# A change to a kernel

A Trainium2 kernel in Tile for eight cores. Each change is traced through the code before it is run; then its result is given, and at the end why.

## The inputs

From the reference program:

~~~python
D_MODEL = 1024
BATCH = 1
SEQ = 1024
DEPTH = 1
CHUNK = 64
BLOCK_Q = 128
SB_HEADS = 8
SB_HEAD_DIM = 64
SB_WIDTH = SB_HEADS * SB_HEAD_DIM
DIFF_HEADS = 4
DIFF_HEAD_DIM = 64
DIFF_WIDTH = DIFF_HEADS * 2 * DIFF_HEAD_DIM
REL_BUCKETS = 32
REL_MAX_DIST = 128
D_FF = 4 * D_MODEL
N_BRANCHES = 2
IN_COLS = 3 * SB_WIDTH + 3 * DIFF_WIDTH + N_BRANCHES * D_MODEL
NORM_EPS = 1e-6
kernel_name = "hybrid_stickbreak_diffattn_block"
_drawn_inputs = setup_float32
def setup_float32(seed: int = 0) -> dict:
    key = jax.random.key(0)
    ks = jax.random.split(key, 20)
    f32 = jnp.float32
    def w(k, shape, fan_in):
        return jax.random.normal(k, shape, f32) * (fan_in ** -0.5)
    def gain(k, shape):
        return 1.0 + 0.02 * jax.random.normal(k, shape, f32)
    return {
        "x": jax.random.normal(ks[0], (BATCH, SEQ, D_MODEL), f32),
        "w_in": w(ks[1], (DEPTH, D_MODEL, IN_COLS), D_MODEL),
        "w_sb_out": w(ks[2], (DEPTH, SB_WIDTH, D_MODEL), SB_WIDTH),
        "w_diff_out": w(ks[3], (DEPTH, DIFF_WIDTH, D_MODEL), DIFF_WIDTH),
        "w_o": w(ks[4], (DEPTH, D_MODEL, D_MODEL), D_MODEL),
        "lambda_q1": 0.1 * jax.random.normal(ks[5], (DEPTH, DIFF_HEAD_DIM), f32),
        "lambda_k1": 0.1 * jax.random.normal(ks[6], (DEPTH, DIFF_HEAD_DIM), f32),
        "lambda_q2": 0.1 * jax.random.normal(ks[7], (DEPTH, DIFF_HEAD_DIM), f32),
        "lambda_k2": 0.1 * jax.random.normal(ks[8], (DEPTH, DIFF_HEAD_DIM), f32),
        "w_subln": gain(ks[9], (DEPTH, 2 * DIFF_HEAD_DIM)),
        "rel_bias": 0.5 * jax.random.normal(ks[10], (REL_BUCKETS, DIFF_HEADS), f32),
        "g_pre_mix": gain(ks[11], (DEPTH, D_MODEL)),
        "g_post_mix": gain(ks[12], (DEPTH, D_MODEL)),
        "g_pre_mlp": gain(ks[13], (DEPTH, D_MODEL)),
        "g_post_mlp": gain(ks[14], (DEPTH, D_MODEL)),
        "w_up": w(ks[15], (DEPTH, D_MODEL, D_FF), D_MODEL),
        "w_down": w(ks[16], (DEPTH, D_FF, D_MODEL), D_FF),
    }
def setup_float32(seed=0):
    import zlib
    import numpy as np
    out = dict(_drawn_inputs(seed))
    spreads = {}
    factors = {'lambda_q1': 64.0,
     'w_subln': 4.401,
     'g_post_mix': 10.551,
     'g_pre_mlp': 12.679,
     'g_post_mlp': 18.233}
    for name, (base, spread) in spreads.items():
        noise = np.random.default_rng([zlib.crc32(name.encode()), seed]).standard_normal(out[name].shape)
        drawn = base * np.exp(spread * noise) if base else spread * noise
        out[name] = __import__('jax').numpy.asarray(drawn.astype(out[name].dtype))
    for name, factor in factors.items():
        out[name] = (out[name] * factor).astype(out[name].dtype)
    return out
def setup_inputs():
    return {k: jnp.asarray(v).astype(jnp.bfloat16) for k, v in setup_float32(0).items()}
~~~

## The kernel

This version passes the check below.

~~~python
import contextlib
import concourse.bass as bass
import concourse.tile as tile
from concourse import mybir
from concourse.libnrt import PhysicalAddress
from concourse.replica_groups import get_dma_mask_from_physical, logical_to_physical_core_id
F32 = mybir.dt.float32
BF = mybir.dt.bfloat16
AF = mybir.ActivationFunctionType
OP = mybir.AluOpType
AX = mybir.AxisListType
POOL = mybir.EngineType.Pool
ALL = [list(range(8))]
EPS = 1e-6
STARTS = [0, 1, 2, 3, 4, 5, 6, 7, 8, 12, 16, 23, 32, 46, 64, 91]
def input_shard_spec():
    return {
        "x": (None, ("core_a", "core_b", "hbm"), None),
        "rel_bias": (None, ("core_a", "core_b")),
        "w_up": (None, None, "hbm"),
        "w_down": (None, "hbm", None),
    }
def route(arm, rank):
    phys = logical_to_physical_core_id(int(arm.logical) - int(arm.logical) % 8 + rank)
    pa = PhysicalAddress.from_phys(phys)
    mask = get_dma_mask_from_physical(arm.pa.phys, phys)
    return dict(pid=pa.pnc, routing_id=pa.rid, dma_engine_mask=mask), bin(mask).count("1")
def kernel(tc, ins, outs):
    nc = tc.nc
    out = outs[0]
    x = ins["x"]
    w_in = ins["w_in"]
    pe, act, dve, pool = nc.tensor, nc.scalar, nc.vector, nc.gpsimd
    act.preload_act_table_set("natural_log_exp_and_others")
    st = contextlib.ExitStack()
    with st:
        cst = st.enter_context(tc.sbuf_pool(name="cst", bufs=1))
        sm = st.enter_context(tc.sbuf_pool(name="sm", bufs=2))
        early = contextlib.ExitStack()
        wk = early.enter_context(tc.sbuf_pool(name="wk", bufs=2))
        ps = st.enter_context(tc.psum_pool(name="ps", bufs=1))
        dram = st.enter_context(tc.tile_pool(name="dram", bufs=1, space=bass.MemoryType.DRAM))
        def bank(shape, dt, name):
            return ps.tile(shape, dt, name=name, tag="bank", bufs=7)
        ident = cst.tile([128, 128], BF, name="ident")
        pool.memset(ident[:], 1.0)
        pool.affine_select(ident[:], ident[:], pattern=[[1, 128]], compare_op=OP.is_equal, fill=0.0, base=0, channel_multiplier=-1)
        identf = cst.tile([128, 128], F32, name="identf")
        onesf = cst.tile([128, 128], F32, name="onesf")
        dve.memset(onesf[:], 1.0)
        epsc = cst.tile([128, 1], F32, name="epsc")
        dve.memset(epsc[:], EPS)
        xown = cst.tile([128, 1024], BF, name="xown")
        nc.sync.dma_start(out=xown[:], in_=x[0, :, :])
        gcol = cst.tile([17, 128], BF, name="gcol")
        nc.sync.dma_start(out=gcol[0:8, :], in_=ins["g_pre_mix"][0, :].rearrange("(k p) -> k p", p=128))
        nc.sync.dma_start(out=gcol[8:16, :], in_=ins["g_pre_mlp"][0, :].rearrange("(k p) -> k p", p=128))
        nc.sync.dma_start(out=gcol[16:17, :], in_=ins["w_subln"][0:1, :])
        pid = nc.partition_id()
        wA = cst.tile([128, 8, 128], BF, name="wA")
        wB = cst.tile([128, 8, 128], BF, name="wB")
        wV = cst.tile([128, 8, 128], BF, name="wV")
        def wcols(off, n):
            return w_in[0, :, bass.ds(off, n)].rearrange("(k p) n -> p k n", p=128)
        nc.sync.dma_start(out=wA[:, :, 0:64], in_=wcols(pid * 64, 64))
        nc.sync.dma_start(out=wA[:, :, 64:128], in_=wcols(pid * 64 + 1536, 64))
        nc.sync.dma_start(out=wB[:, :, 0:64], in_=wcols(pid * 64 + 512, 64))
        nc.sync.dma_start(out=wB[:, :, 64:128], in_=wcols(pid * 64 + 2048, 64))
        tab0 = cst.tile([1, 32], BF, name="tab0")
        nc.sync.dma_start(out=tab0[:], in_=ins["rel_bias"][:, 0:1].rearrange("b o -> o b"))
        wsb = cst.tile([128, 4, 1024], BF, name="wsb")
        wG = cst.tile([128, 8, 2048], BF, name="wG", tag="wG")
        wdf = cst.tile([128, 4, 1024], BF, name="wdf")
        wo = cst.tile([128, 8, 1024], BF, name="wo")
        wup = cst.tile([128, 8, 2048], BF, name="wup")
        gpostB = cst.tile([128, 1024], BF, name="gpostB")
        gpmB = cst.tile([128, 1024], BF, name="gpmB")
        lams = []
        for n in ("lambda_q1", "lambda_k1", "lambda_q2", "lambda_k2"):
            lt = cst.tile([128, 64], BF, name="l_" + n)
            lams.append((lt, ins[n][0:1, :].to_broadcast([128, 64])))
        queue = []
        paced = []
        def sync_dep(a, b):
            tc.add_manual_dep(a.ins, b.ins.name, mybir.DependencyInfo(mybir.DependencyClass.Sync, mybir.DependencyReason.DATA), reason="pace")
        def pload(dst, src, first=None):
            d = nc.sync.dma_start(out=dst, in_=src)
            if first is not None:
                sync_dep(d, first)
            if paced:
                tc.add_manual_dep(d.ins, paced[-1].ins.name, mybir.DependencyInfo(mybir.DependencyClass.NoSync, mybir.DependencyReason.DATA), reason="order")
            if len(paced) >= 3:
                sync_dep(d, paced[-3])
            paced.append(d)
            return d
        def load_rest(first):
            pload(wV[:, :, 0:64], wcols(pid * 64 + 1024, 64), first)
            pload(wV[:, :, 64:128], wcols(pid * 64 + 2560, 64))
            for k in range(8):
                pload(wG[:, k, :], w_in[0, 128 * k:128 * k + 128, 3072:5120])
            for k in range(2):
                pload(wsb[:, 2 * k:2 * k + 2, :], ins["w_sb_out"][0, 256 * k:256 * k + 256, :].rearrange("(k p) n -> p k n", p=128))
            for lt, src in lams:
                pload(lt[:], src)
            for k in range(2):
                pload(wdf[:, 2 * k:2 * k + 2, :], ins["w_diff_out"][0, 256 * k:256 * k + 256, :].rearrange("(k p) n -> p k n", p=128))
            for k in range(4):
                pload(wo[:, 2 * k:2 * k + 2, :], ins["w_o"][0, 256 * k:256 * k + 256, :].rearrange("(k p) n -> p k n", p=128))
            pload(gpostB[:], ins["g_post_mix"][0:1, :].to_broadcast([128, 1024]))
            for k in range(2):
                pload(wup[:, k, :], ins["w_up"][0, 128 * k:128 * k + 128, :])
        ntri = cst.tile([128, 128], BF, name="ntri")
        pool.memset(ntri[:], -1.0)
        pool.affine_select(ntri[:], ntri[:], pattern=[[-1, 128]], compare_op=OP.is_ge, fill=0.0, base=0, channel_multiplier=1)
        nones = cst.tile([128, 128], BF, name="nones")
        pool.memset(nones[:], -1.0)
        cap = cst.tile([128, 128], BF, name="cap")
        pool.memset(cap[:], 3.0e38)
        pool.affine_select(cap[:], cap[:], pattern=[[1, 128]], compare_op=OP.is_gt, fill=0.0, base=0, channel_multiplier=-1)
        hTs = [cst.tile([128, 8, 4, 128], BF, name="hT%d" % i, tag="hT%d" % i) for i in range(2)]
        zb = cst.tile([128, 512], BF, name="zb")
        dve.memset(zb[:], 0.0)
        def warm(n):
            wb = bank([128, 512], F32, "wb")
            for _ in range(n):
                pe.matmul(wb[:], lhsT=zb[:, 0:128], rhs=zb[:], start=True, stop=True)
        qTs = cst.tile([128, 1024], BF, name="qTs")
        qTd = cst.tile([128, 1024], BF, name="qTd")
        dve.memset(qTs[64:128, :], 0.0)
        dve.memset(qTd[0:64, :], 0.0)
        kT = cst.tile([128, 1024], BF, name="kT")
        V = cst.tile([128, 3, 8, 64], BF, name="V")
        lcum = cst.tile([128, 1024], BF, name="lcum")
        dve.memset(lcum[:], 0.0)
        yps = ps.tile([128, 8, 64], F32, name="yps", tag="acc", bufs=1)
        def rms_rstd(ss, scale, name, bias=None, w=1):
            r = sm.tile([128, w], F32, name=name)
            act.activation(r[:], ss, AF.Ln, scale=scale, bias=epsc[:] if bias is None else bias)
            act.activation(r[:], r[:], AF.Exp, scale=-0.5)
            return r
        PEe, ACTe, DVEe = (mybir.EngineType.PE, mybir.EngineType.Activation, mybir.EngineType.DVE)
        order = contextlib.ExitStack()
        order.enter_context(tc.manual_schedule(engines={PEe, ACTe, DVEe}))
        dve.tensor_copy(identf[:], ident[:])
        ss = sm.tile([128, 1], F32, name="ss")
        warm(5)
        junk = wk.tile([128, 1024], BF, name="P", bufs=3)
        act.activation(junk[:], xown[:], AF.Square, accum_out=ss[:])
        r = rms_rstd(ss[:], 1.0 / 1024, "rstd")
        pt = [bank([128, n, 128], BF, "pt") for n in (4, 4)]
        gps = bank([128, 32], BF, "gps")
        for k in range(8):
            pe.transpose(pt[k // 4][:, k % 4, :], xown[:, 128 * k:128 * k + 128], ident[:])
            if k == 2:
                pe.transpose(gps[:, 0:17], gcol[:], ident[0:17, 0:17])
        gT = cst.tile([128, 17], BF, name="gT")
        dve.tensor_copy(gT[:], gps[:, 0:17])
        gTf = cst.tile([128, 16], F32, name="gTf")
        dve.tensor_copy(gTf[:], gps[:, 0:16])
        subw = cst.tile([128, 1], F32, name="subw")
        xg = cst.tile([128, 8, 128], BF, name="xg")
        dve.tensor_tensor(xg[:, 0:4, :], pt[0][:], gT[:, 0:4].unsqueeze(2).to_broadcast([128, 4, 128]), OP.mult)
        for k in range(4, 8):
            act.activation(xg[:, k, :], pt[1][:, k - 4, :], AF.Copy, scale=gTf[:, k:k + 1])
        rall = cst.tile([128, 8, 132], F32, name="rall")
        pay = cst.tile([128, 132], F32, name="pay")
        dve.memset(pay[:, 128:132], 0.0)
        hown = cst.tile([128, 8, 128], BF, name="hown")
        with tc.collective(replica_groups=ALL, shared_outs=[hTs[0][:], hTs[1][:], rall[:]], sems=3, stream="h") as cc:
            incs = []
            for i in range(2):
                incs.append(cc.remote_dma_broadcast_einops(hTs[i][:].rearrange("p r k c -> p r (k c)"), xg[:, 4 * i:4 * i + 4, :].rearrange("p k c -> p (k c)"), remote_sem=cc.sems[i], repeat="R p f -> S p R f"))
            sem2 = cc.sems[2]
            dg = cst.tile([128, 128], F32, name="dg")
            dve.tensor_scalar(dg[:], identf[:], r[:], None, OP.mult)
            prs = bank([128, 128], F32, "prs")
            pe.matmul(prs[:], lhsT=onesf[:], rhs=dg[:], start=True, stop=True)
            warm(14)
            dve.tensor_copy(pay[:, 0:128], prs[:])
            dve.tensor_copy(pay[:, 128:129], r[:])
            inc2 = cc.remote_dma_broadcast_einops(rall[:], pay[:], remote_sem=sem2, repeat="R p f -> S p R f")
            dve.tensor_tensor(hown[:], xg[:], pay[:, 0:128].unsqueeze(1).to_broadcast([128, 8, 128]), OP.mult)
            dve.tensor_scalar(subw[:], gT[:, 16:17], 0.8, None, OP.mult)
            tab = cst.tile([1, 32], F32, name="tab")
            tabf = cst.tile([1, 32], F32, name="tabf")
            dve.tensor_copy(tabf[:], tab0[:])
            dve.tensor_scalar(tab[:], tabf[:], tabf[0:1, 15:16], None, OP.subtract)
            gvec = cst.tile([1, 384], BF, name="gvec")
            dve.memset(gvec[:], 0.0)
            for b in range(16):
                lo = STARTS[b]
                hi = STARTS[b + 1] - 1 if b < 15 else 255
                if b < 15:
                    dve.tensor_copy(gvec[0:1, 255 - hi:255 - lo + 1], tab[0:1, b:b + 1].to_broadcast([1, hi - lo + 1]))
                lo2, hi2 = max(lo, 1), min(hi, 63)
                if hi2 >= lo2:
                    dve.tensor_copy(gvec[0:1, 255 + lo2:255 + hi2 + 1], tab[0:1, 16 + b:17 + b].to_broadcast([1, hi2 - lo2 + 1]))
            gd = dram.tile([1, 384], BF, name="gd")
            nc.gpsimd.dma_start(out=gd[:], in_=gvec[:])
            brev = cst.tile([128, 256], BF, name="brev")
            gap = gd[:]
            nc.gpsimd.dma_start(out=brev[:], in_=bass.AP(gap.tensor, gap.offset, [[1, 128], [1, 256]]))
            pool.memset(brev[64:128, 192:256], -1.0e30)
            jrev = cst.tile([128, 128], BF, name="jrev")
            pool.memset(jrev[:], 1.0)
            pool.affine_select(jrev[:], jrev[:], pattern=[[1, 128]], compare_op=OP.is_equal, fill=0.0, base=-127, channel_multiplier=1)
            for i in range(2):
                cc.wait_inc(cc.sems[i], incs[i], acquire=[hTs[i][:]])
            cc.wait_inc(sem2, inc2, acquire=[rall[:]])
        last = {}
        PRI = {
            ('qk', 0): 0.17, ('v', 0): 0.1, ('g', 0): 0.95, ('qk', 1): 0.11, ('v', 1): 0.27, ('g', 1): 1.16,
            ('qk', 2): 0.08, ('v', 2): 0.1, ('g', 2): 1.29, ('qk', 3): 0.01, ('v', 3): 0.1, ('g', 3): 1.66,
            ('df', 0): 0.73, ('sb', 0, 0): 0.74, ('sb', 0, 1): 0.56, ('df', 1): 0.66, ('sb', 1, 0): 0.04, ('sb', 1, 1): 0.23,
            ('df', 2): 0.96, ('sb', 2, 0): 0.14, ('sb', 2, 1): 0.05, ('df', 3): 0.71, ('sb', 3, 0): -0.1, ('sb', 3, 1): 0.04,
            ('df', 4): 0.56, ('sb', 4, 0): 3.14, ('sb', 4, 1): 0.08, ('df', 5): 0.51, ('sb', 5, 0): 0.22, ('sb', 5, 1): 0.09,
            ('df', 6): 0.04, ('sb', 6, 0): 0.08, ('sb', 6, 1): 0.06, ('df', 7): 0.31, ('sb', 7, 0): 1.87, ('sb', 7, 1): 0.02,
            'lam': 1.1, 'so': 1.19, 'm': 3.49, 'vx': 4.55, 'lc': 0.14,
        }
        ALLOW = {"bank": 7, "sb": 6, "df": 3}
        FREE = {"pe": 0.0, "act": 0.0, "dve": 0.0}
        slots = {r: [0.0] * n for r, n in ALLOW.items()}
        done = {}
        units = []
        last = {}
        def op(eng, cost, need=(), alloc=None, free=None, sets=(), lat=0.25):
            return dict(eng=eng, cost=cost, need=need, alloc=alloc or {}, free=free or {}, sets=sets, lat=lat)
        def add(name, gen, t=0.0):
            units.append([PRI.get(name, 0.0), gen, next(gen), t])
        def run_units():
            while units:
                best = None
                for u in units:
                    o = u[2]
                    if any(k not in done for k in o["need"]) or any(len(slots[r]) < n for r, n in o["alloc"].items()):
                        continue
                    t = max([u[3], FREE.get(o["eng"], 0.0)] + [done[k] for k in o["need"]])
                    for r, n in o["alloc"].items():
                        t = max(t, sorted(slots[r])[n - 1])
                    key = t + u[0]
                    if best is None or key < best[0]:
                        best = (key, t, u)
                assert best is not None, [u[2] for u in units]
                _, t, u = best
                o = u[2]
                for r, n in o["alloc"].items():
                    slots[r] = sorted(slots[r])[n:]
                end = t + o["cost"]
                if o["eng"] in FREE:
                    FREE[o["eng"]] = end
                for r, n in o["free"].items():
                    slots[r] += [end + 0.2] * n
                for k in o["sets"]:
                    done[k] = end + o["lat"]
                try:
                    u[2] = next(u[1])
                    u[3] = end + (0.08 if u[2]["eng"] == o["eng"] else o["lat"])
                except StopIteration:
                    units.remove(u)
        PC = 0.0005
        def AC(n):
            return 0.07 + 0.00083 * n
        def DC(n):
            return 0.08 + 0.00104 * n
        def u_qk(p):
            c0 = 256 * p
            for i in range(4):
                half = i // 2
                yield op("pe", 1024 * PC, alloc={"bank": 1} if i == 0 else None, need=[("h", half)])
                if i == 0:
                    pab = bank([128, 512], F32, "pab")
                wt, cc0 = (wB, 256) if i % 2 else (wA, 0)
                for k in range(4):
                    last.setdefault("pe", pe.matmul(pab[:, cc0:cc0 + 256], lhsT=wt[:, 4 * half + k, :], rhs=hTs[half][:, 2 * p:2 * p + 2, k, :], start=(i == 0 and k == 0), stop=(half == 1 and k == 3), skip_group_check=True))
            pq = pab[:, 0:256].rearrange("p (t c) -> p t c", t=2)
            pk = pab[:, 256:512].rearrange("p (t c) -> p t c", t=2)
            rs = rall[:, 2 * p:2 * p + 2, 0:128]
            def v2(tile_, lo):
                return tile_[lo:lo + 64, c0:c0 + 256].rearrange("p (t c) -> p t c", t=2)
            yield op("dve", DC(256), sets=[("q", 2 * p), ("q", 2 * p + 1)])
            dve.scalar_tensor_tensor(v2(qTs, 0), pq[0:64], 0.125, rs[0:64], OP.mult, OP.mult)
            yield op("dve", DC(256), sets=[("k", 2 * p), ("k", 2 * p + 1)])
            dve.tensor_tensor(kT[:, c0:c0 + 256].rearrange("p (t c) -> p t c", t=2), pk, rs, OP.mult)
            yield op("dve", DC(256), sets=[("qd", 2 * p), ("qd", 2 * p + 1)], free={"bank": 1})
            dve.scalar_tensor_tensor(v2(qTd, 64), pq[64:128], 0.125, rs[64:128], OP.mult, OP.mult)
        def u_v(p):
            for i in range(4):
                half, u = i // 2, i % 2
                yield op("pe", 512 * PC, alloc={"bank": 1} if i == 0 else None, need=[("wV",), ("h", half)])
                if i == 0:
                    pv = bank([128, 2, 128], F32, "pv")
                for k in range(4):
                    pe.matmul(pv[:, u, :], lhsT=hTs[half][:, 2 * p + u, k, :], rhs=wV[:, 4 * half + k, :], start=(i == 0 and k == 0), stop=(half == 1 and k == 3), skip_group_check=True)
            for u in range(2):
                t = 2 * p + u
                yield op("act", AC(128), sets=[("v", t)], free={"bank": 1} if u else None)
                act.activation(V[:, 0:2, t, :], pv[:, u, :].rearrange("p (a d) -> p a d", a=2), AF.Copy, scale=rall[:, t, 128:129])
        def u_vx():
            yield op("none", 4.0, need=[("v", t) for t in range(8)], sets=[("vd",)])
            with tc.collective(replica_groups=ALL, shared_outs=[V[:, 2]], sems=1, stream="v") as cc:
                (sem,) = cc.sems
                for arm in tc.SwitchCoreId([POOL], n=128):
                    to, n = route(arm, (int(arm.logical) % 8) ^ 1)
                    cc.remote_dma(V[:, 2], V[:, 1], remote_sem=sem, **to)
                cc.wait_inc(sem, 16, acquire=[V[:, 2]])
        def u_lcum(j, c, L, lo, hi):
            n = hi - lo
            need = [("o1", j, c)] + ([("lc", j + 1, c)] if j < 4 * c + 3 else [])
            yield op("dve", 0.07 + 0.00055 * n, need=need, sets=[("lc", j, c)])
            dve.tensor_tensor(lcum[:, lo:hi], lcum[:, lo:hi], L[:, :n], OP.add)
        def u_stick(j, c):
            lo, hi = max(128 * j, 512 * c), 512 * c + 512
            n = hi - lo
            qn = [("q", t) for t in range(lo // 128, hi // 128)]
            yield op("pe", n * PC, need=[("k", j)] + qn, alloc={"bank": 1, "sb": 1})
            z = bank([128, 512], F32, "z")
            pe.matmul(z[:, :n], lhsT=kT[:, 128 * j:128 * j + 128], rhs=qTs[:, lo:hi], start=True, stop=True)
            yield op("act", AC(n))
            e = wk.tile([128, 512], F32, name="e", bufs=6)
            act.activation(e[:, :n], z[:, :n], AF.Exp)
            yield op("act", AC(n), sets=[("ln", j, c)])
            last["ln"] = act.activation(e[:, :n], e[:, :n], AF.Ln, bias=1.0)
            yield op("dve", DC(n))
            L = wk.tile([128, 512], BF, name="L", bufs=6)
            dve.scalar_tensor_tensor(L[:, :n], z[:, :n], 20.0, e[:, :n], OP.max, OP.min)
            diag = lo == 128 * j
            if diag:
                yield op("dve", 0.14)
                dve.tensor_tensor(L[:, 0:128], L[:, 0:128], cap[:], OP.min)
            yield op("pe", n * PC)
            pe.matmul(z[:, :n], lhsT=ntri[:], rhs=L[:, :n], start=False, stop=True, skip_group_check=True)
            if j < 4 * c + 3:
                yield op("pe", n * PC, need=[("lc", j + 1, c)], sets=[("o1", j, c)])
                pe.matmul(z[:, :n], lhsT=nones[:], rhs=lcum[:, lo:hi], start=False, stop=True, skip_group_check=True)
            else:
                done[("o1", j, c)] = 0.0
            if j > 0:
                add("lc", u_lcum(j, c, L, lo, hi), FREE["pe"])
            yield op("act", AC(n), free={"bank": 1})
            w = wk.tile([128, 512], BF, name="w", bufs=6)
            act.activation(w[:, :n], z[:, :n], AF.Exp)
            if diag:
                yield op("dve", 0.14)
                dve.tensor_tensor(w[:, 0:128], w[:, 0:128], cap[:], OP.min)
            first = (j, c) == (7, 1)
            yield op("pe", n // 128 * 64 * PC, need=[("v", j)] + ([] if first else [("pv", 7, 1)]), sets=[("pv", j, c)], free={"sb": 1})
            for a in range(n // 128):
                t = lo // 128 + a
                pe.matmul(yps[:, t, :], lhsT=w[:, 128 * a:128 * a + 128], rhs=V[:, 0, j, :], start=first, stop=(j == 0), skip_group_check=True)
        dsend = cst.tile([128, 8, 128], BF, name="dsend")
        def u_diff(t):
            nk = 128 * (t + 1)
            cks = [(a, min(a + 512, nk)) for a in range(0, nk, 512)]
            nc_ = len(cks)
            ss_ = []
            for i, (a, b) in enumerate(cks):
                yield op("pe", (b - a + 128) * PC, need=[("qd", t), ("bias",)] + [("k", j) for j in range(a // 128, b // 128)] + ([("s", t + 1)] if t < 7 else []), alloc={"bank": 1, "df": 1} if i == 0 else {"bank": 1}, sets=[("s", t)] if i == nc_ - 1 else [])
                s_ = bank([128, 512], F32, "s_")
                ss_.append(s_)
                pe.matmul(s_[:, :b - a], lhsT=qTd[:, 128 * t:128 * t + 128], rhs=kT[:, a:b], start=True, stop=True)
                for o in range(2):
                    kt = t - 1 + o
                    if a <= 128 * kt < b:
                        pe.matmul(s_[:, 128 * kt - a:128 * kt - a + 128], lhsT=jrev[:], rhs=brev[:, 128 * o:128 * o + 128], start=False, stop=True, skip_group_check=True)
            nm = sm.tile([128, 2], F32, name="nm", bufs=4)
            for i, (a, b) in enumerate(cks):
                yield op("dve", DC(b - a))
                dve.tensor_reduce(nm[:, i:i + 1], ss_[i][:, :b - a], AX.X, OP.max, negate=True)
            if nc_ == 2:
                yield op("dve", 0.1)
                dve.tensor_tensor(nm[:, 0:1], nm[:, 0:1], nm[:, 1:2], OP.min)
            P = wk.tile([128, 1024], BF, name="P", bufs=3)
            l = sm.tile([128, 2], F32, name="l", bufs=4)
            for i, (a, b) in enumerate(cks):
                yield op("act", AC(b - a) + 0.1, free={"bank": 1})
                act.activation(P[:, a:b], ss_[i][:, :b - a], AF.Exp, bias=nm[:, 0:1], accum_out=l[:, i:i + 1])
            yield op("pe", nk * PC, alloc={"bank": 1})
            tp = bank([128, 8, 128], BF, "tp")
            for j in range(t + 1):
                pe.transpose(tp[:, j, :], P[:, 128 * j:128 * j + 128], ident[:])
            h = (t + 2) // 2
            PT = wk.tile([128, 8, 128], BF, name="PT", bufs=3)
            yield op("dve", 0.08 + 0.07 * (t + 1), free={"bank": 1})
            dve.tensor_copy(PT[:, 0:t + 1, :], tp[:, 0:t + 1, :])
            yield op("pe", nk * PC, need=[("vd",)], alloc={"bank": 1})
            o_ = bank([128, 128], F32, "o_")
            for j in range(t + 1):
                pe.matmul(o_[:], lhsT=PT[:, j, :], rhs=V[:, 1:3, j, :], start=(j == 0), stop=(j == t))
            yield op("dve", 0.5, free={"bank": 1, "df": 1}, sets=[("d", t)])
            rl = sm.tile([128, 1], F32, name="rl", bufs=4)
            if nc_ == 2:
                dve.tensor_tensor(l[:, 0:1], l[:, 0:1], l[:, 1:2], OP.add)
            dve.reciprocal(rl[:], l[:, 0:1])
            dve.tensor_scalar(dsend[:, t, :], o_[:], rl[:], None, OP.mult)
        sg = cst.tile([128, 16, 128], BF, name="sg")
        def u_gate(g):
            for m in range(4):
                yield op("pe", 1024 * PC, need=[("wG",)], alloc={"bank": 1} if m == 0 else None)
                if m == 0:
                    pg = bank([128, 4, 128], F32, "pg")
                c = 128 * (4 * g + m)
                for k in range(8):
                    pe.matmul(pg[:, m, :], lhsT=wG[:, k, c:c + 128], rhs=hown[:, k, :], start=(k == 0), stop=(k == 7))
            eg = wk.tile([128, 512], F32, name="e", bufs=6)[:].rearrange("p (m c) -> p m c", m=4)
            yield op("act", AC(512), free={"bank": 1})
            act.activation(eg, pg[:], AF.Exp, scale=-1.0)
            yield op("act", AC(512))
            act.activation(eg, eg, AF.Ln, bias=1.0)
            yield op("act", AC(512), sets=[("g", g)])
            act.activation(sg[:, 4 * g:4 * g + 4, :], eg, AF.Exp, scale=-1.0)
        ysend = cst.tile([128, 8, 64], BF, name="ysend")
        yrecv = cst.tile([128, 8, 64], BF, name="yrecv")
        yT = cst.tile([128, 4, 128], BF, name="yT")
        t1 = cst.tile([128, 8, 128], BF, name="t1")
        def u_sbout():
            yield op("dve", DC(512), need=[("pv", 0, 0), ("pv", 0, 1)])
            dve.tensor_copy(ysend[:], yps[:])
            with tc.collective(replica_groups=ALL, shared_outs=[yrecv[:]], sems=1, stream="a") as cc:
                (sem,) = cc.sems
                inc = cc.remote_dma_broadcast_einops(yrecv[:], ysend[:], remote_sem=sem, rearrange="R p S f -> S p R f")
                cc.wait_inc(sem, inc, acquire=[yrecv[:]])
            yield op("none", 5.0)
            yield op("pe", 512 * PC, alloc={"bank": 1})
            tpy = bank([128, 4, 128], BF, "tpy")
            yr = yrecv[:].rearrange("p (a b) f -> p a (b f)", b=2)
            for a in range(4):
                pe.transpose(tpy[:, a, :], yr[:, a, :], ident[:])
            yield op("dve", 0.34, free={"bank": 1})
            dve.tensor_copy(yT[:], tpy[:])
            for hh in range(2):
                yield op("pe", 2048 * PC, need=[("g", hh)], alloc={"bank": 1})
                psb = bank([128, 4, 128], F32, "psb")
                for nt in range(4):
                    for k in range(4):
                        c = 128 * (4 * hh + nt)
                        pe.matmul(psb[:, nt, :], lhsT=wsb[:, k, c:c + 128], rhs=yT[:, k, :], start=(k == 0), stop=(k == 3))
                yield op("dve", DC(512), free={"bank": 1}, sets=[("t1", hh)])
                sl = slice(4 * hh, 4 * hh + 4)
                dve.tensor_tensor(t1[:, sl, :], sg[:, sl, :], psb[:], OP.mult)
        neglam = cst.tile([128, 1], F32, name="neglam")
        mT = cst.tile([128, 8, 128], BF, name="mT")
        drecv = cst.tile([128, 8, 128], BF, name="drecv")
        def u_dx():
            yield op("none", 0.0, need=[("d", t) for t in range(8)])
            with tc.collective(replica_groups=ALL, shared_outs=[drecv[:]], sems=1, stream="a") as cc:
                (sem,) = cc.sems
                inc = cc.remote_dma_broadcast_einops(drecv[:], dsend[:], remote_sem=sem, rearrange="R p S f -> S p R f")
                cc.wait_inc(sem, inc, acquire=[drecv[:]])
            yield op("none", 2.7)
            dr = drecv[:].rearrange("p (h b) f -> p h b f", b=2)
            yd = wk.tile([128, 512], F32, name="e", bufs=6)[:].rearrange("p (h c) -> p h c", h=4)
            for o in range(2):
                yield op("dve", 0.42)
                ydi = dve.scalar_tensor_tensor(yd[:, :, 64 * o:64 * o + 64], dr[:, :, 1, 64 - 64 * o:128 - 64 * o], neglam[:], dr[:, :, 0, 64 * o:64 * o + 64], OP.mult, OP.add)
            load_down(ydi)
            ydq = wk.tile([128, 512], F32, name="e", bufs=6)[:].rearrange("p (h c) -> p h c", h=4)
            dss = wk.tile([128, 4], F32, name="dss", bufs=1)
            yield op("dve", 0.7, sets=[("dss",)])
            dve.tensor_tensor(ydq[:, 2:4, :], yd[:, 2:4, :], yd[:, 2:4, :], OP.mult)
            dve.tensor_reduce(dss[:, 2:4], ydq[:, 2:4, :], AX.X, OP.add)
            yield op("act", 0.9)
            for h in range(2):
                act.activation(ydq[:, h, :], yd[:, h, :], AF.Square, accum_out=dss[:, h:h + 1])
            drs = rms_rstd(dss[:], 1.0 / 128, "drs", w=4)
            ydn = wk.tile([128, 4, 128], BF, name="ydn", bufs=1)
            yield op("dve", 0.48, sets=[("ydn",)])
            dve.tensor_tensor(ydn[:, 1:4, :], yd[:, 1:4, :], drs[:, 1:4].unsqueeze(2).to_broadcast([128, 3, 128]), OP.mult)
            yield op("act", 0.2)
            act.activation(ydn[:, 0, :], yd[:, 0, :], AF.Copy, scale=drs[:, 0:1])
            ydT = wk.tile([128, 4, 128], BF, name="ydT", bufs=1)
            tpd = []
            for h in range(2):
                yield op("pe", 0.13, alloc={"bank": 1})
                tpd.append(bank([128, 2, 128], BF, "tpd"))
                for a in range(2):
                    pe.transpose(tpd[h][:, a, :], ydn[:, 2 * h + a, :], ident[:])
            yield op("act", 0.3, free={"bank": 1})
            act.activation(ydT[:, 0:2, :], tpd[0][:], AF.Copy, scale=subw[:])
            yield op("dve", 0.3, free={"bank": 1})
            dve.tensor_scalar(ydT[:, 2:4, :], tpd[1][:], subw[:], None, OP.mult)
            for q_ in range(4):
                yield op("pe", 1024 * PC, alloc={"bank": 1})
                pdf = bank([128, 2, 128], F32, "pdf")
                for nn in range(2):
                    nt = 2 * q_ + nn
                    for k in range(4):
                        pe.matmul(pdf[:, nn, :], lhsT=wdf[:, k, 128 * nt:128 * nt + 128], rhs=ydT[:, k, :], start=(k == 0), stop=(k == 3))
                add("m", u_merge(q_, pdf), FREE["pe"] + 0.2)
        def u_merge(q_, pdf):
            sl = slice(2 * q_, 2 * q_ + 2)
            yield op("dve", 0.55, need=[("t1", q_ // 2), ("g", 2 + q_ // 2)], free={"bank": 1})
            dve.tensor_tensor(mT[:, sl, :], sg[:, 8 + 2 * q_:10 + 2 * q_, :], pdf[:], OP.mult)
            dve.tensor_tensor(mT[:, sl, :], mT[:, sl, :], t1[:, sl, :], OP.add)
        def u_lam():
            lsum = wk.tile([128, 2], F32, name="lsum", bufs=1)
            lj = wk.tile([128, 64], F32, name="lj", bufs=1)
            for i in range(2):
                yield op("dve", 0.3, need=[("lamw",)])
                dve.tensor_tensor(lj[:], lams[2 * i][0][:], lams[2 * i + 1][0][:], OP.mult)
                dve.tensor_reduce(lsum[:, i:i + 1], lj[:], AX.X, OP.add)
            lexp = wk.tile([128, 2], F32, name="lexp", bufs=1)
            yield op("act", 0.1)
            act.activation(lexp[:], lsum[:], AF.Exp)
            yield op("dve", 0.2)
            dve.tensor_tensor(neglam[:], lexp[:, 1:2], lexp[:, 0:1], OP.subtract)
            dve.tensor_scalar(neglam[:], neglam[:], 0.2, None, OP.subtract)
        wdn = cst.tile([128, 16, 1024], BF, name="wdn", tag="wG")
        def load_down(first):
            for k in range(2, 8):
                pload(wup[:, k, :], ins["w_up"][0, 128 * k:128 * k + 128, :], first if k == 2 else None)
            pload(gpmB[:], ins["g_post_mlp"][0:1, :].to_broadcast([128, 1024]))
            for k in range(8):
                pload(wdn[:, 2 * k:2 * k + 2, :], ins["w_down"][0, 256 * k:256 * k + 256, :].rearrange("(k p) n -> p k n", p=128))
        def u_load():
            yield op("none", 0.0, need=[("q", 7)])
            load_rest(last["pe"])
        sticks = [(7, 1), (6, 1), (5, 1), (4, 1), (3, 1), (3, 0), (2, 1), (2, 0), (1, 1), (1, 0), (0, 1), (0, 0)]
        done[("h", 0)] = 0.0
        done[("h", 1)] = 3.0
        done[("bias",)] = 8.0
        done[("wG",)] = 20.0
        done[("wV",)] = 6.5
        add("vx", u_vx())
        add("ld", u_load())
        for i, p in enumerate((3, 2, 1, 0)):
            add(("qk", p), u_qk(p))
            add(("v", p), u_v(p))
        for j, c in sticks:
            add(("sb", j, c), u_stick(j, c))
        for i, t in enumerate(range(7, -1, -1)):
            add(("df", t), u_diff(t))
        add("so", u_sbout())
        add("dx", u_dx())
        done[("lamw",)] = 35.0
        add("lam", u_lam())
        for g in range(4):
            add(("g", g), u_gate(g))
        run_units()
        order.close()
        early.close()
        late = st.enter_context(tc.sbuf_pool(name="late", bufs=1, reuse_waits="tile"))
        pieces = ((0, 512), (512, 768), (768, 1024))
        po = [bank([128, b - a], F32, "po") for a, b in pieces]
        for i, ks in ((0, range(4)), (1, range(4)), (2, range(4)), (0, range(4, 8)), (1, range(4, 8)), (2, range(4, 8))):
            a, b = pieces[i]
            for k in ks:
                pe.matmul(po[i][:], lhsT=mT[:, k, :], rhs=wo[:, k, a:b], start=(k == 0), stop=(k == 7))
        ss1 = late.tile([128, 3], F32, name="ss1")
        junk1 = late.tile([128, 1024], BF, name="junk1")
        pg1 = late.tile([128, 1024], BF, name="pg1")
        b1 = late.tile([128, 1], F32, name="b1")
        for i, (a, b) in enumerate(pieces):
            act.activation(junk1[:, a:b], po[i][:], AF.Square, accum_out=ss1[:, i:i + 1])
            dve.tensor_tensor(pg1[:, a:b], po[i][:], gpostB[:, a:b], OP.mult)
            if i == 1:
                dve.tensor_tensor(b1[:], ss1[:, 0:1], ss1[:, 1:2], OP.add)
                dve.tensor_scalar(b1[:], b1[:], 1.0 / 1024, EPS, OP.mult, OP.add)
        r1 = rms_rstd(ss1[:, 2:3], 1.0 / 1024, "r1", bias=b1[:])
        dr1 = late.tile([128, 128], BF, name="dr1")
        dve.tensor_scalar(dr1[:], ident[:], r1[:], None, OP.mult)
        x2T = late.tile([128, 8, 128], BF, name="x2T")
        cuts = ((0, 2), (2, 5), (5, 8))
        tpx = [bank([128, b - a, 128], F32, "tpx") for a, b in cuts]
        for (a, b), tp_ in zip(cuts, tpx):
            for k in range(a, b):
                pe.matmul(tp_[:, k - a, :], lhsT=xown[:, 128 * k:128 * k + 128], rhs=ident[:], start=(k == a), stop=False, skip_group_check=True)
        for (a, b), tp_ in zip(cuts, tpx):
            for k in range(a, b):
                pe.matmul(tp_[:, k - a, :], lhsT=pg1[:, 128 * k:128 * k + 128], rhs=dr1[:], start=False, stop=True, skip_group_check=True)
            if a == 0:
                for k in range(a, b):
                    act.activation(x2T[:, k, :], tp_[:, k - a, :], AF.Copy, scale=gTf[:, 8 + k:9 + k])
            else:
                dve.tensor_tensor(x2T[:, a:b, :], tp_[:], gT[:, 8 + a:8 + b].unsqueeze(2).to_broadcast([128, b - a, 128]), OP.mult)
        x2 = late.tile([128, 1024], BF, name="x2")
        for c in range(2):
            sl = slice(512 * c, 512 * c + 512)
            dve.scalar_tensor_tensor(x2[:, sl], pg1[:, sl], r1[:], xown[:, sl], OP.mult, OP.add)
        xpT = late.tile([128, 8, 128], BF, name="xpT")
        with tc.collective(replica_groups=ALL, shared_outs=[xpT[:]], sems=1, stream="x") as cc:
            (sem,) = cc.sems
            for arm in tc.SwitchCoreId([POOL], n=128):
                to, n = route(arm, (int(arm.logical) % 8) ^ 1)
                cc.remote_dma(xpT[:], x2T[:], remote_sem=sem, **to)
            cc.wait_inc(sem, 16, acquire=[xpT[:]])
        ss2 = late.tile([128, 1], F32, name="ss2")
        act.activation(junk1[:], x2[:], AF.Square, accum_out=ss2[:])
        r2 = rms_rstd(ss2[:], 1.0 / 1024, "r2")
        r2s = late.tile([128, 1], F32, name="r2s")
        dve.tensor_tensor(r2s[:], r2[:], r2[:], OP.mult)
        r24 = late.tile([128, 1], F32, name="r24")
        dve.tensor_scalar(r24[:], r2s[:], r2s[:], 1.0 / 1024, OP.mult, OP.mult)
        uT = late.tile([128, 2, 16, 128], BF, name="uT")
        def up(slot, src):
            for g in range(4):
                pu = bank([128, 4, 128], F32, "pu")
                for m in range(4):
                    c = 128 * (4 * g + m)
                    for k in range(8):
                        pe.matmul(pu[:, m, :], lhsT=wup[:, k, c:c + 128], rhs=src[:, k, :], start=(k == 0), stop=(k == 7))
                rl_ = late.tile([128, 4, 128], BF, name="rl_", bufs=2)
                act.activation(rl_[:], pu[:], AF.Relu)
                dve.tensor_tensor(uT[:, slot, 4 * g:4 * g + 4, :], rl_[:], rl_[:], OP.mult)
        up(0, x2T)
        up(1, xpT)
        def down(slot, name):
            pd = [bank([128, 512], F32, name) for _ in range(2)]
            for c in range(2):
                for k in range(16):
                    pe.matmul(pd[c][:], lhsT=uT[:, slot, k, :], rhs=wdn[:, k, 512 * c:512 * c + 512], start=(k == 0), stop=(k == 15))
            return pd
        pdp = down(1, "pdp")
        part = late.tile([128, 1024], BF, name="part")
        for c in range(2):
            sl = slice(512 * c, 512 * c + 512)
            act.activation(part[:, sl], pdp[c][:], AF.Copy)
        prv = late.tile([128, 1024], BF, name="prv")
        with tc.collective(replica_groups=ALL, shared_outs=[prv[:]], sems=1, stream="p") as cc:
            (sem,) = cc.sems
            for arm in tc.SwitchCoreId([POOL], n=128):
                to, n = route(arm, (int(arm.logical) % 8) ^ 1)
                cc.remote_dma(prv[:], part[:], remote_sem=sem, **to)
            cc.wait_inc(sem, 16, acquire=[prv[:]])
        mg = late.tile([128, 1024], F32, name="mg")
        ss3 = late.tile([128, 3], F32, name="ss3")
        b3 = late.tile([128, 1], F32, name="b3")
        for i, (a, b) in enumerate(((0, 512), (512, 768), (768, 1024))):
            pdo = bank([128, 512], F32, "pdo")
            n = b - a
            for k in range(16):
                pe.matmul(pdo[:, :n], lhsT=uT[:, 0, k, :], rhs=wdn[:, k, a:b], start=(k == 0), stop=(k == 15))
                if k == 12:
                    pe.matmul(pdo[:, :n], lhsT=ident[:], rhs=prv[:, a:b], start=False, stop=False)
            act.activation(junk1[:, a:b], pdo[:, :n], AF.Square, accum_out=ss3[:, i:i + 1])
            dve.scalar_tensor_tensor(mg[:, a:b], pdo[:, :n], r2s[:], gpmB[:, a:b], OP.mult, OP.mult)
            if i == 1:
                dve.tensor_tensor(b3[:], ss3[:, 0:1], ss3[:, 1:2], OP.add)
                dve.tensor_scalar(b3[:], b3[:], r24[:], EPS, OP.mult, OP.add)
        r3 = rms_rstd(ss3[:, 2:3], r24[:], "r3", bias=b3[:])
        fins = []
        for c in range(2):
            sl = slice(512 * c, 512 * c + 512)
            fin = late.tile([128, 512], BF, name="fin%d" % c)
            dve.scalar_tensor_tensor(fin[:], mg[:, sl], r3[:], x2[:, sl], OP.mult, OP.add)
            fins.append(fin)
        falls = [cst.tile([128, 4, 2, 512], BF, name="fall%d" % c, tag="hT%d" % c) for c in range(2)]
        parts = [falls[c][:, i] for c in range(2) for i in range(4)]
        with tc.collective(replica_groups=ALL, shared_outs=parts, sems=8, stream="g") as cc:
            sems = cc.sems
            for arm in tc.SwitchCoreId([POOL], n=128):
                r = int(arm.logical) % 8
                if r:
                    to, n = route(arm, 0)
                    for c in range(2):
                        cc.remote_dma(falls[c][:, r // 2, r % 2, :], fins[c][:], remote_sem=sems[4 * c + r // 2], **to)
                else:
                    cc.wait_entry_barrier(synchronizes=parts)
                    base = int(arm.logical)
                    me = arm.pa.phys
                    for c in range(2):
                        for i in range(4):
                            tot = 0
                            for q in (2 * i, 2 * i + 1):
                                if q:
                                    src = logical_to_physical_core_id(base + q)
                                    tot += bin(get_dma_mask_from_physical(src, me)).count("1")
                            cc.wait_inc(sems[4 * c + i], tot, acquire=[parts[4 * c + i]])
        with tc.If(pid == 0):
            for c in range(2):
                nc.sync.dma_start(out=out[0, 0:128, 512 * c:512 * c + 512], in_=fins[c][:])
            for c in range(2):
                sl = slice(512 * c, 512 * c + 512)
                nc.scalar.dma_start(out=out[0, 128:256, sl], in_=falls[c][:, 0, 1, :])
                for i in range(1, 4):
                    eng = nc.sync if i % 2 else nc.scalar
                    eng.dma_start(out=out[0, 256 * i:256 * i + 256, sl].rearrange("(r p) f -> p r f", p=128), in_=falls[c][:, i])
~~~

## The check

Each version is built for the chip and then run in the instruction-level simulator with its race detector on. The run must end, and the outputs must be finite and agree with the reference within bounds. A version can fail by a data race, a semaphore race, a deadlock, NaN or inf, wrong values, a read of memory that it has not written, or a refusal by the build. The simulator fills memory that was never written with NaN and refuses most reads of bytes that still belong to an earlier tile. Tile gives a tile its slot at its first write; tiles of one tag take their slots in the order in which the code first writes them, while other ready work may be reordered; a deadlock over slots is found when the kernel is built.

## Change 1, to the kernel above

~~~diff
--- before.py
+++ after.py
@@ -209,13 +209,13 @@
             cc.wait_inc(sem2, inc2, acquire=[rall[:]])
         last = {}
         PRI = {
-            ('qk', 0): 0.17, ('v', 0): 0.1, ('g', 0): 0.95, ('qk', 1): 0.11, ('v', 1): 0.27, ('g', 1): 1.16,
-            ('qk', 2): 0.08, ('v', 2): 0.1, ('g', 2): 1.29, ('qk', 3): 0.01, ('v', 3): 0.1, ('g', 3): 1.66,
-            ('df', 0): 0.73, ('sb', 0, 0): 0.74, ('sb', 0, 1): 0.56, ('df', 1): 0.66, ('sb', 1, 0): 0.04, ('sb', 1, 1): 0.23,
-            ('df', 2): 0.96, ('sb', 2, 0): 0.14, ('sb', 2, 1): 0.05, ('df', 3): 0.71, ('sb', 3, 0): -0.1, ('sb', 3, 1): 0.04,
-            ('df', 4): 0.56, ('sb', 4, 0): 3.14, ('sb', 4, 1): 0.08, ('df', 5): 0.51, ('sb', 5, 0): 0.22, ('sb', 5, 1): 0.09,
-            ('df', 6): 0.04, ('sb', 6, 0): 0.08, ('sb', 6, 1): 0.06, ('df', 7): 0.31, ('sb', 7, 0): 1.87, ('sb', 7, 1): 0.02,
-            'lam': 1.1, 'so': 1.19, 'm': 3.49, 'vx': 4.55, 'lc': 0.14,
+            ('qk', 0): 0.14, ('v', 0): 0.4, ('g', 0): 0.79, ('qk', 1): 0.13, ('v', 1): 0.18, ('g', 1): 0.83,
+            ('qk', 2): 0.1, ('v', 2): -0.25, ('g', 2): 0.3, ('qk', 3): 0.04, ('v', 3): 0.14, ('g', 3): 1.15,
+            ('df', 0): 0.48, ('sb', 0, 0): 0.54, ('sb', 0, 1): 0.59, ('df', 1): 0.61, ('sb', 1, 0): 0.17, ('sb', 1, 1): 0.44,
+            ('df', 2): 0.43, ('sb', 2, 0): 0.0, ('sb', 2, 1): 0.18, ('df', 3): 0.6, ('sb', 3, 0): -0.06, ('sb', 3, 1): 0.23,
+            ('df', 4): 0.4, ('sb', 4, 0): 0.13, ('sb', 4, 1): -0.09, ('df', 5): 0.25, ('sb', 5, 0): 0.01, ('sb', 5, 1): -0.08,
+            ('df', 6): 0.41, ('sb', 6, 0): 2.97, ('sb', 6, 1): -0.09, ('df', 7): 0.33, ('sb', 7, 0): -0.6, ('sb', 7, 1): -0.38,
+            'lam': 1.19, 'so': 0.93, 'vx': 1.18, 'lc': 0.15, 'm': 3.26,
         }
         ALLOW = {"bank": 7, "sb": 6, "df": 3}
         FREE = {"pe": 0.0, "act": 0.0, "dve": 0.0}
@@ -450,7 +450,7 @@
             dr = drecv[:].rearrange("p (h b) f -> p h b f", b=2)
             yd = wk.tile([128, 512], F32, name="e", bufs=6)[:].rearrange("p (h c) -> p h c", h=4)
             for o in range(2):
-                yield op("dve", 0.42)
+                yield op("dve", 0.42, need=[("lam",)])
                 ydi = dve.scalar_tensor_tensor(yd[:, :, 64 * o:64 * o + 64], dr[:, :, 1, 64 - 64 * o:128 - 64 * o], neglam[:], dr[:, :, 0, 64 * o:64 * o + 64], OP.mult, OP.add)
             load_down(ydi)
             ydq = wk.tile([128, 512], F32, name="e", bufs=6)[:].rearrange("p (h c) -> p h c", h=4)
@@ -501,7 +501,7 @@
             lexp = wk.tile([128, 2], F32, name="lexp", bufs=1)
             yield op("act", 0.1)
             act.activation(lexp[:], lsum[:], AF.Exp)
-            yield op("dve", 0.2)
+            yield op("dve", 0.2, sets=[("lam",)])
             dve.tensor_tensor(neglam[:], lexp[:, 1:2], lexp[:, 0:1], OP.subtract)
             dve.tensor_scalar(neglam[:], neglam[:], 0.2, None, OP.subtract)
         wdn = cst.tile([128, 16, 1024], BF, name="wdn", tag="wG")
~~~

### Trace

1. The diff has three hunks.
 - `PRI`: every number used as a tie-breaking bias in `run_units` is replaced. This alters the order in which PE, ACT and DVE work is emitted under `manual_schedule`. Through that order it touches the tags bank, e, L, w, P and PT, plus `yps`, `lcum`, `V` and `wV`.
 - `u_dx`: both reads of `neglam` gain `need=[("lam",)]`.
 - `u_lam`: the last DVE op gains `sets=[("lam",)]`.
 No shape, size, semaphore or operand changes.

2. Does the new key close or block anything? `run_units` stores `done[k]` when it picks an op, then calls `next(u[1])`, which runs the code after that yield. When ("lam",) appears, the two DVE instructions that write `neglam` are emitted before any other unit is considered. `u_dx` can be picked only afterwards, so the write precedes the read in code. `u_lam` itself needs only ("lamw",), preset to 35.0, and takes no slot. There is no cycle, and ("lam",) collides with no other key.

3. Some keys are preset constants and not tied to emission: `done[("wV",)] = 6.5`, while `wV` is written only in `load_rest`, reached from `u_load` with need ("q", 7). ('v', 2) is now -0.25, so its key can be as low as 6.25. Can the V matmul be emitted before the load? PE quarters cost 0.512. By hand:
 - qk3 i0 runs 0 to 0.512, and qk2 i0 to 1.024 (key 0.612 against 0.632).
 - qk3 i1 runs to 1.536, qk2 i1 to 2.048, qk1 i0 to 2.56, qk0 i0 to 3.072.
 - qk3 i2 has key 3.112 and runs to 3.584; qk2 i2 has 3.684 against 3.704 and runs to 4.096; qk3 i3 runs to 4.608.
 - The first DVE op of qk3 has t = 4.858 and key 4.898, costs 0.346 and ends at 5.204, so ("q", 7) is 5.454.
 - "ld" has bias 0, so its key is 5.454.
 This is below 6.25, so the `wV` DMAs are emitted first. The margin is about 0.8, and no read of unwritten `wV` follows. The same call emits `wG`, the lambdas, `wdf` and `wo`, whose users start at 20 or later.

4. Can `run_units` run out of slots and hit its assert? Seven banks, six "sb", three "df".
 - A stick holds its bank until its w op. It waits on ("lc", j + 1, c), so a later stick could starve an earlier one only by taking all six sb first. The qk units arrive in the order 3, 2, 1, 0, and (7,1) has the lowest bias of the early sticks, -0.38. It starts first, and (6,1), (5,1), (4,1) follow near -0.09.
 - pv needs v, which needs one bank; sticks drop their bank before pv, so a bank comes free.
 - A diff with two chunks holds one bank while asking for another, but need ("s", t+1) allows only one such unit at a time.
 - Four `pdf` banks may wait for merges. Gates and `u_sbout` then need one bank at a time from the other three.
 The values ('sb', 6, 0): 2.97 and ('sb', 7, 0): -0.6 name sticks not in `sticks`, so they do nothing.

5. Can the emitted order deadlock on real slots? A bank is returned to the model only as its last reader is emitted, so live banks in code order never exceed seven, and `yps` is the eighth. P and PT stay within df = 3 against bufs=3; nm and l have 4.

6. The tag e is not modelled beyond sb: sticks, gates, `yd` and `ydq` share six slots. A stick's e lives from its Exp to its L op. At an equal ACT time the lower bias goes first, and a unit's own next ACT op is delayed only 0.08, so a few are interleaved, not six. Gates free theirs after three ACT ops. Late in the phase `yd`, `ydq` and at most four gate tiles total six. An overflow would need a long DVE lag, which the sub-1.0 biases of sticks do not produce.

7. L has a further reader in `u_lcum`, which may outlive the sb slot. o1(j) needs lc(j + 1), so at most one pending lcum per c remains after its stick ends. Its key is the o1 time plus 0.15 and the DVE wait. The stick must still do an ACT exp and a PE pv, so lcum normally precedes sb release. This is a residual risk, without a shown failure.

8. Could `yps` be wrong? `start=first` is used only by (7,1), and all other pv ops need ("pv", 7, 1). The Trainium skill's PSUM page says such a start clears the bits of the whole bank, so the later columns overwrite first and then add. That ordering is enforced.
 `u_sbout` needs only pv(0,0) and pv(0,1). Can pv(1,c) come later? o1(0,c) waits for lc(1,c), itself after o1(1,c), so stick (1,c) has a lead of about 0.9 and the lower bias (0.17 against 0.54, 0.44 against 0.59). 'so' adds 0.93 more. All contributions are emitted before the copy.

9. 'vx' falls from 4.55 to 1.18, so the exchange is emitted sooner. Its need lists all eight ("v", t), so every write of `V[:, 1]` is earlier in code. The reads of `V[:, 1:3]` need ("vd",). All cores share one order, so the collectives match, and "so" or "dx" may come first on stream "a".

10. `wdn` takes the slot of `wG`. Are gates possibly emitted after `load_down`? Then the DMA waits for those matmuls, and gates wait on nothing in that load chain: no cycle. The gate biases also fell (g3 1.66 to 1.15), which moves them earlier.

11. Weighing: no definite fault was found. The riskiest access is the V projection's read of `wV` against its preset time; "ld" at 5.454 before 6.25 closes it. The remaining doubt is an unmodelled overflow of tag e or L becoming a build-time deadlock. The forecast is that the version passes.

Verdict before the run: it passes the check (chance of passing: 85 in 100).

### Result

The version passed the check.

## Why change 1 passed

A near version read memory that it had not written, or went out of bounds:

~~~text
concourse.bass_interp.WorkerFailure: Worker process crashed during simulation: 1 (exit code 1), 2 (exit code 1), 3 (exit code 1), 4 (exit code 1), 6 (exit code 1), 7 (exit code 1), 8 (exit code 1)
Worker 1 raised RuntimeError: Attempt to read data for sbuf tensor neglam_293 (id: 60) accessed memory that's uninitialized
(The other workers' errors are in this exception's `raised`, and on stderr.)
~~~

From that version to this one:

~~~diff
--- before.py
+++ after.py
@@ -210,11 +210,11 @@
         last = {}
         PRI = {
-            ('qk', 0): 0.17, ('v', 0): -0.03, ('g', 0): 0.72, ('qk', 1): 0.12, ('v', 1): 0.37, ('g', 1): 0.82,
-            ('qk', 2): 0.1, ('v', 2): 0.37, ('g', 2): 1.22, ('qk', 3): 0.05, ('v', 3): 0.05, ('g', 3): 0.78,
-            ('df', 0): 0.36, ('sb', 0, 0): 0.75, ('sb', 0, 1): 0.64, ('df', 1): 0.63, ('sb', 1, 0): 0.55, ('sb', 1, 1): 0.38,
-            ('df', 2): 0.65, ('sb', 2, 0): 0.25, ('sb', 2, 1): 0.16, ('df', 3): 0.71, ('sb', 3, 0): 0.15, ('sb', 3, 1): 0.05,
-            ('df', 4): 0.69, ('sb', 4, 0): 5.79, ('sb', 4, 1): 0.02, ('df', 5): 0.39, ('sb', 5, 0): -0.41, ('sb', 5, 1): -0.0,
-            ('df', 6): 0.26, ('sb', 6, 0): -0.27, ('sb', 6, 1): 0.01, ('df', 7): 0.02, ('sb', 7, 0): -0.12, ('sb', 7, 1): -0.01,
-            'lam': 1.31, 'so': 0.28, 'vx': 0.14, 'lc': 0.16, 'm': 5.95,
+            ('qk', 0): 0.14, ('v', 0): 0.4, ('g', 0): 0.79, ('qk', 1): 0.13, ('v', 1): 0.18, ('g', 1): 0.83,
+            ('qk', 2): 0.1, ('v', 2): -0.25, ('g', 2): 0.3, ('qk', 3): 0.04, ('v', 3): 0.14, ('g', 3): 1.15,
+            ('df', 0): 0.48, ('sb', 0, 0): 0.54, ('sb', 0, 1): 0.59, ('df', 1): 0.61, ('sb', 1, 0): 0.17, ('sb', 1, 1): 0.44,
+            ('df', 2): 0.43, ('sb', 2, 0): 0.0, ('sb', 2, 1): 0.18, ('df', 3): 0.6, ('sb', 3, 0): -0.06, ('sb', 3, 1): 0.23,
+            ('df', 4): 0.4, ('sb', 4, 0): 0.13, ('sb', 4, 1): -0.09, ('df', 5): 0.25, ('sb', 5, 0): 0.01, ('sb', 5, 1): -0.08,
+            ('df', 6): 0.41, ('sb', 6, 0): 2.97, ('sb', 6, 1): -0.09, ('df', 7): 0.33, ('sb', 7, 0): -0.6, ('sb', 7, 1): -0.38,
+            'lam': 1.19, 'so': 0.93, 'vx': 1.18, 'lc': 0.15, 'm': 3.26,
         }
         ALLOW = {"bank": 7, "sb": 6, "df": 3}
@@ -451,5 +451,5 @@
             yd = wk.tile([128, 512], F32, name="e", bufs=6)[:].rearrange("p (h c) -> p h c", h=4)
             for o in range(2):
-                yield op("dve", 0.42)
+                yield op("dve", 0.42, need=[("lam",)])
                 ydi = dve.scalar_tensor_tensor(yd[:, :, 64 * o:64 * o + 64], dr[:, :, 1, 64 - 64 * o:128 - 64 * o], neglam[:], dr[:, :, 0, 64 * o:64 * o + 64], OP.mult, OP.add)
             load_down(ydi)
@@ -502,5 +502,5 @@
             yield op("act", 0.1)
             act.activation(lexp[:], lsum[:], AF.Exp)
-            yield op("dve", 0.2)
+            yield op("dve", 0.2, sets=[("lam",)])
             dve.tensor_tensor(neglam[:], lexp[:, 1:2], lexp[:, 0:1], OP.subtract)
             dve.tensor_scalar(neglam[:], neglam[:], 0.2, None, OP.subtract)
~~~

The place that broke in the near version is the read of `neglam[:]` in `u_dx`. `run_units` emits instructions in order of modelled time plus bias, and DVE is under `manual_schedule`, so code order decides whether the read follows the write.

The kernel before the change named no dependence there. Only its modelled times, with `done[("lamw",)] = 35.0` and 'lam' at 1.1, put `u_lam` first. The near version also lacked the key, and its table let the read be emitted first. The message fits: "sbuf tensor neglam_293 ... uninitialized". That this read was the `scalar_tensor_tensor` in `u_dx` follows from the code, since `u_lam` reads `neglam` only after writing it and nothing else reads it.

Here `need=[("lam",)]` blocks that read until `sets=[("lam",)]` has been stored. The same pick then resumes the generator, which emits both writes to `neglam` before another unit is considered. This holds for any table. The new `PRI` also differs from the near version's; the new table without the key was not run. The deciding rule comes from the code of `run_units`; the message shows what its absence cost under the near version's table.

On a chip. No chip run of this version is shown, and a pass in the simulator leaves that open.

The trace in hindsight. The forecast was right. Step 2 decided it: both writes are emitted before the read in `u_dx` can be picked. Its words "`u_dx` can be picked only afterwards" are too wide: the two "none" ops of `u_dx` do not need the key and may be picked earlier. Step 3's recount holds: 5.454 for "ld" against 6.25.

Step 4 is false in "only by taking all six sb first": a stick needs a bank as well, so with four `pdf` banks held, three later sticks would use up the seven.

Steps 6 and 7 (tags e and L) and step 8's "lead of about 0.9" rest on estimated timing, not on a key. The pass settles those doubts for this table. Step 11 ranks `wV` as riskiest, while the near version broke on `neglam`.

To carry over. When a change retunes biases that decide the emission order, check each tile passed between units for a `need`/`sets` pair. Where there is only a preset time, compute the emission order for the new table.
